# A change to a kernel

A Trainium2 kernel in raw Bass. Each change is traced through the code before it is run; then its result is given, and at the end why.

## The inputs

From the reference program:

~~~python
D_MODEL = 1024
BATCH = 1
SEQ = 256
DEPTH = 2
GRID_W = 64
CTX_LEN = 256
N_MIXERS = 2
N_RET_LAYERS = (DEPTH + 1) // 2
N_DIFF_LAYERS = DEPTH // 2
RET_HEADS = 4
RET_DK = D_MODEL // RET_HEADS
RET_DV = 2 * RET_DK
RET_CHUNK = 128
RET_IN = 2 * RET_HEADS * RET_DK + 3 * RET_HEADS * RET_DV
DIFF_HEADS = 8
DIFF_D = D_MODEL // (2 * DIFF_HEADS)
DIFF_Q_BLOCK = 128
FFN_HIDDEN = ((8 * D_MODEL // 3 + 127) // 128) * 128
CONV_W = 3
ROPE_BASE = 10000.0
EPS = 1e-6
DEPTH_2 = 1
HEAD_DIM = 64
N_HEADS_A = 8
N_HEADS_B = 8
D_A = N_HEADS_A * HEAD_DIM
D_B = N_HEADS_B * HEAD_DIM
N_IDX_HEADS = 8
IDX_DIM = 64
D_RNN = 512
N_RNN_BLOCKS = 8
RNN_BLOCK = D_RNN // N_RNN_BLOCKS
CONV_WIDTH = 4
LRU_C = 8.0
D_FF = 4 * D_MODEL
MOBA_BLOCK = 256
MOBA_TOPK = 3
DSA_MAX_TOPK = 256
Q_BLOCK = 128
N_BUCKETS = 32
MAX_DISTANCE = 128
N_BRANCHES = 3
N_ATTN_HEADS = N_HEADS_A + N_HEADS_B
NEG = -1e30
D_IN = sum(IN_SPLITS)
IN_OFFSETS = tuple(int(o) for o in np.cumsum(IN_SPLITS)[:-1])
def setup_inputs(seed=0):
    out = dict(first_inputs(seed))
    for name, value in second_inputs(seed + 1).items():
        if name != "x":
            out[name + "_2"] = value
    return out
def setup_inputs(seed=0):
    import zlib
    import numpy as np
    out = dict(_drawn_inputs(seed))
    spreads = {}
    factors = {'diff_lq1': 2.963,
     'diff_lk1': 4.29,
     'diff_lq2': 2.922,
     'diff_lk2': 3.953,
     'ffn_conv_b': 5.168,
     'b_r_2': 8.0,
     'b_i_2': 4.522}
    for name, (base, spread) in spreads.items():
        noise = np.random.default_rng([zlib.crc32(name.encode()), seed]).standard_normal(out[name].shape)
        drawn = base * np.exp(spread * noise) if base else spread * noise
        out[name] = __import__('jax').numpy.asarray(drawn.astype(out[name].dtype))
    for name, factor in factors.items():
        out[name] = (out[name] * factor).astype(out[name].dtype)
    return out
~~~

## The kernel

This version passes the check below. Parts that the changes do not touch are left out, as marked.

~~~python
import math
from contextlib import ExitStack
import numpy as np
import concourse.bass as bass
from concourse import mybir
ALU = mybir.AluOpType
ACT = mybir.ActivationFunctionType
AX = mybir.AxisListType
F32 = mybir.dt.float32
F32R = mybir.dt.float32r
BF16 = mybir.dt.bfloat16
P = 128
D = 1024
KD = D // P
SEQ, CTX = 256, 256
# ... lines 16 to 20 left out
FT = FH // P
DH, DD = 8, 64
# ... lines 23 to 28 left out
UNIT = 1024
# ... lines 30 to 104 left out
class Track:
    def __init__(self, eng):
        self.eng, self.n, self.i, self.per, self.start, self.last = eng, {}, None, {}, {}, None
# ... lines 108 to 110 left out
    def mark(self, ins, sem):
        ins.then_inc(sem, 1)
        self.n[sem.name] = self.n.get(sem.name, 0) + 1
        self.last = sem
    def settle(self):
        if self.last is not None:
            self.eng.wait_ge(self.last, self.value(self.last))
# ... lines 118 to 140 left out
def ds(i, n):
    return slice(i, i + n) if isinstance(i, int) else bass.ds(i, n)
def build(nc, a, out):
    ctx = ExitStack()
    with ctx:
        def sb(name, shape, dt=F32):
            return ctx.enter_context(nc.sbuf_tensor(name, shape, dt))
# ... lines 148 to 151 left out
        raw = sb("raw", [P, SLOTS, UNIT])
        wh = sb("wh", [P, SLOTS, UNIT], F32R)
        wl = sb("wl", [P, SLOTS, UNIT], F32R)
        uh = sb("uh", [P, KD, TOK], F32R)
        ul = sb("ul", [P, KD, TOK], F32R)
        ah = sb("ah", [P, SLOTS, TOK], F32R)
        al = sb("al", [P, SLOTS, TOK], F32R)
        c32 = sb("cvec", [P, KD, 32])
        picks = sb("pick", [P, 76])
        res = sb("res", [P, 4, D])
        junk = sb("junk", [P, D], BF16)
        ident = sb("ident", [P, P])
        kdif = sb("kdif", [P, 256])
        adas = sb("adas", [P, 2, 256])
        rows = sb("rows", [P, 5, P])
        gcol = sb("gcol", [P, 113])
        fcol = sb("fcol", [P, 104])
        fcol2 = sb("fcol2", [P, 88])
# ... lines 170 to 176 stand in the diff
        epsc = sb("epsc", [P, 1])
        spare = sb("spare", [1, 1])
        ARENA = 79 * 256
        arena = sb("arena", [P, ARENA])
        ps = ctx.enter_context(nc.psum_tensor("ps", [P, 8, 512], F32))
# ... lines 182 to 210 left out
        aring = area(71, 2, UNIT)
# ... lines 212 to 222 left out
        ah8, al8 = (v[:, :, :].rearrange("p j (k n) -> p (j k) n", k=2) for v in (ah, al))
# ... lines 224 to 229 left out
        dpt = area(60, 2, 4, SEQ)
        dy = area(38, 2, 2, P)
# ... lines 232 to 271 left out
        def blocks_of(nt, half, mine):
            if nt == 4:
                return [(b, c, half * 4 + b, c) for b in (2 * mine, 2 * mine + 1) for c in range(2)]
            return [(mine, c, half * 4 + 2 * mine + c, 0) for c in range(2)]
# ... lines 276 to 281 stand in the diff
        hi_done = sem("hi_done")
        lo_done = sem("lo_done")
        ak_hi, ak_lo = sem("ak_hi"), sem("ak_lo")
        unit_used = sem("unit_used")
# ... lines 286 to 288 left out
        act_own = sem("act_own")
        vec_own = sem("vec_own")
# ... lines 291 to 334 left out
        dscored, dmax_ready = sem("dscored"), sem("dmax_ready")
        dexp_done, dprob_ready = sem("dexp_done"), sem("dprob_ready")
        dprob_turned, dpt_ready = sem("dprob_turned"), sem("dpt_ready")
        dvalued, drms_done, dy_ready = sem("dvalued"), sem("drms_done"), sem("dy_ready")
        dy_turned, dyt_hi, dyt_lo = sem("dy_turned"), sem("dyt_hi"), sem("dyt_lo")
# ... lines 340 to 462 left out
        def _(pe):
            S, G, A = Count(), Count(), Count()
# ... lines 465 to 470 left out
            def three(o, lh, ll, rh, rl, first, last):
# ... lines 472 to 539 left out
            def turn_rows(batch, n, loads):
                pe.wait_ge(rows_loaded[batch], 16 * loads)
                begin_row()
                pe.transpose(ps[:, main, 0:n], rows[0:n, batch, :], ident[0:n, 0:n]).then_inc(turned, 1)
# ... lines 544 to 645 left out
            def turn_gate(q, half):
                pe.wait_ge(ada_taken, 5 + q)
                pe.transpose(ps[0:16, half + 3, 256:256 + P], gate_cols, ident[:, :]).then_inc(gate_turned, 1)
# ... lines 649 to 692 left out
            for h in range(RH):
# ... lines 694 to 719 left out
                for j in dense_tokens(side):
# ... lines 721 to 724 left out
                    elif j == 1:
# ... lines 726 to 729 left out
                    elif j == 2:
# ... lines 731 to 736 left out
                for j in dense_tokens(main):
# ... lines 738 to 740 left out
                    elif j == 1:
# ... lines 742 to 744 left out
                for j in dense_tokens(side):
# ... lines 746 to 750 left out
                    elif j == 1:
# ... lines 752 to 770 left out
            last = G.now()
            G.next()
            for s, j in project_rows(main, 0):
                if (s, j) == (0, 0):
                    pe.wait_ge(emptied, last)
                    attend(pb, BWD_READS, (0, 1), side)
                elif (s, j) == (0, 2):
                    pe.wait_ge(gated, 4 * RH - 1)
                    attend(pb, BWD_READS, (2, 3), side)
                elif (s, j) == (1, 1):
                    pe.wait_ge(gated, 4 * RH)
                    turn_y(0, side)
                elif (s, j) == (1, 2):
# ... lines 784 to 812 left out
            for i in range(11):
# ... lines 814 to 822 left out
                elif i in (4, 6, 8):
                    pe.wait_ge(ada_taken, 10 + i // 2)
                elif i == 9:
                    mods_emptied(9)
                for j in dense_features(half):
# ... lines 828 to 831 left out
                    elif i in (3, 5, 7) and j == 2:
                        turn_mods(6 + i // 2, other)
                    elif i == 8 and j == 1:
# ... lines 835 to 852 left out
            def project_parts(x_half, c_half):
# ... lines 854 to 874 left out
                for tiles in ((0, 1), (2, 3)):
                    for j in range(SLOTS):
# ... lines 877 to 884 left out
                        elif j == SLOTS - 1:
# ... lines 886 to 892 left out
            heads_v = 4 - heads_q
            def turn_qk(i):
                pe.wait_ge(qk_rot, RH + i + 1)
                for h in range(2):
                    for t in range(2):
                        pe.transpose(ps[:, heads_q, h * SEQ + t * P:h * SEQ + (t + 1) * P], dqk[:, t, h * P:(h + 1) * P], ident[:, :])
                for h in range(2):
                    for t in range(4):
                        mm = pe.transpose(ps[:, heads_q + 1 + h, t * P:(t + 1) * P],
                                          dqk[:, t, 256 + h * P:256 + (h + 1) * P], ident[:, :])
                mm.then_inc(dqk_turned, 1)
            def score(i, h, t):
# ... lines 905 to 940 stand in the diff
                g = G.next()
                if i:
                    pe.wait_ge(dqkt_ready, i)
                    if i > 1:
                        pe.wait_ge(dpt_ready, 2 * i - 2)
# ... lines 946 to 965 left out
            def project_v(i):
                g = G.next()
                if i:
                    pe.wait_ge(dexp_done, 4 * i)
                else:
                    pe.wait_ge(emptied, g - 1)
                for j in units():
                    for k in range(2):
                        f = 2 * j + k
                        for t in range(4):
                            mm = three(ps[:, heads_v + t, 0:256],
# ... lines 977 to 982 left out
            def attend_early(p, j):
                if j == 0:
                    if p:
                        values(p - 1)
                    score(p, 0, 0)
                elif j == 1:
                    score(p, 0, 1)
                    if p:
                        turn_dy(p - 1)
                elif j == 2:
                    score(p, 1, 0)
                    score(p, 1, 1)
            def project_heads():
                G.next()
                pe.wait_ge(dqkt_ready, DH // 2)
                pe.wait_ge(dpt_ready, DH - 2)
                for s in range(2):
# ... lines 1000 to 1012 stand in the diff
                                                   wh[:, j, c * 512:(c + 1) * 512], wl[:, j, c * 512:(c + 1) * 512], k == 0, k == KD - 1)
                                if 1 in z:
                                    mm.then_inc(unit_used, 1)
                                elif j == 3:
                                    mm.then_inc(rows_done, 1)
                                if not apart:
                                    yield k
            for i in range(DH // 2):
                for j in project_qk(i):
                    if i:
                        attend_early(i - 1, j)
                    elif j == 2:
                        pe.wait_ge(y_gated, 8)
                        turn_part(10, norm_b[1][2:4], heads_v)
                for j in project_v(i):
                    if j == 1:
                        turn_qk(i)
                    elif i and j == 2:
# ... lines 1031 to 1047 stand in the diff
                G.enter(i, 2)
                step_features(SEQ, fresh=True)
                step_features(SEQ)
            S.leave(5)
            G.leave(5)
# ... lines 1053 to 1075 left out
            def head_rows(h):
                return slice(64 * (h % 2), 64 * (h % 2) + 64), h // 2
            def turn_keys(half):
                for t in range(2):
                    mm = pe.transpose(ps[:, half, t * P:(t + 1) * P], ki2[:, t, :], ident[:, :])
# ... lines 1081 to 1088 left out
            def recurrent_gates(half):
                pe.wait_ge(mix_loaded, 64)
                pe.wait_ge(xcv_ready, 1)
                for z in range(2):
                    for b in range(8):
                        r, m = slice(64 * (b % 2), 64 * (b % 2) + 64), b // 2
# ... lines 1095 to 1106 left out
            def turn_probabilities(n, half):
                pe.wait_ge(prob_ready, n + 1)
                e = lg[:, n % 2, :]
                for x in range(4):
                    o = (x % 2) * SEQ
                    pe.transpose(ps[:, half + x // 2, o:o + P], e[:, 1024 + x * P:1024 + (x + 1) * P], ident[:, :])
                    pe.transpose(ps[:, half + x // 2, o + P:o + SEQ], e[:, x * SEQ:x * SEQ + P], ident[:, :])
                    mm = pe.transpose(ps[:, half + 2, x * P:(x + 1) * P], e[:, x * SEQ + P:(x + 1) * SEQ], ident[:, :])
# ... lines 1115 to 1143 left out
            for j, o in mix_step("f"):
# ... lines 1145 to 1147 left out
                elif j == 2:
# ... lines 1149 to 1156 left out
            for j, o in mix_step("f"):
# ... lines 1158 to 1160 left out
                elif j == 1:
                    pe.wait_ge(keys_ready, 1)
                    turn_probabilities(1, o)
                elif j == 2:
                    attend_values(1, o + 3)
            pe.wait_ge(yab_lo, 2)
            for j, o in mix_step("f"):
# ... lines 1168 to 1170 left out
                elif j == 2:
# ... lines 1172 to 1183 left out
            for j, o in mix_step("t"):
# ... lines 1185 to 1187 left out
                elif j == 2:
# ... lines 1189 to 1191 left out
            for j, o in mix_step("t"):
# ... lines 1193 to 1195 left out
                elif j == 2:
# ... lines 1197 to 1199 left out
            for j, o in mix_step("t"):
# ... lines 1201 to 1203 left out
                elif j == 1:
# ... lines 1205 to 1211 left out
            def rows_by_tile(half, lh8, ll8, kt, first, last, done):
                base = S.next() * SLOTS
                for t in range(2):
                    for j in range(SLOTS):
                        pe.wait_ge(lo_done, base + j + 1)
                        for c in range(2):
                            mm = three(ps[:, half + 2 * t + c, :], lh8[:, kt + j, t * P:(t + 1) * P], ll8[:, kt + j, t * P:(t + 1) * P],
                                       wh[:, j, c * 512:(c + 1) * 512], wl[:, j, c * 512:(c + 1) * 512],
                                       first and j == 0, last and j == SLOTS - 1)
                        if t:
                            mm.then_inc(unit_used, 1)
                        elif j == SLOTS - 1:
                            mm.then_inc(done, 1)
                        yield t, j
            def turn_merged(t, half):
                pe.wait_ge(merged, t + 1)
                for f in range(KD):
                    mm = pe.transpose(ps[:, half + 2 * t + f // 4, (f % 4) * P:(f % 4 + 1) * P],
                                      mg[:, 2 * t + f // 4, (f % 4) * P:(f % 4 + 1) * P], ident[:, :])
                mm.then_inc(mg_turned, 1)
            for kt in (0, 4):
                pe.wait_ge(yab_lo, 2 + kt // 2)
                hb = open_group()
                step_down(lambda t: hb + 2 * t, range(2), True, True, late=False, kt=kt, src=(ah8, al8))
# ... lines 1236 to 1246 left out
            for t, j in rows_by_tile(half, ctx_h, ctx_l, 0, True, False, wo_rows):
                if (t, j) == (0, 0):
                    turn_merged(1, 4 - half)
                elif (t, j) == (0, 3):
# ... lines 1251 to 1263 left out
        def _(act):
# ... lines 1265 to 1269 left out
            def split(size=UNIT, late=None, n=0, units=range(SLOTS)):
                s = W.next() if units[-1] == SLOTS - 1 else W.now()
                if late:
                    A.next()
                for j in units:
                    act.wait_ge(raw_loaded[j], s * 32 + 160)
                    if not (isinstance(s, int) and s == 0):
                        act.wait_ge(unit_used, s * SLOTS + (j - SLOTS + 1))
                    T.mark(act.activation(wh[:, j, 0:size], raw[:, j, 0:size], ACT.Copy), hi_done)
                    if late:
                        T.mark(act.activation(ah[:, j, 0:n], late(j), ACT.Copy), ak_hi)
# ... lines 1281 to 1295 left out
            def keep_ada(n, bank):
# ... lines 1297 to 1299 left out
                T.mark(act.activation(adas[:, n % 2, :], ps[:, bank, 0:256], ACT.Copy), ada_kept)
            def row_square(src, t, square, root, done):
                T.settle()
                T.mark(act.activation(junk[:, :], src, ACT.Square, scale=float(D) ** -0.5,
                                      accum_out=st[:, square + t:square + t + 1]), act_own)
                T.settle()
                T.mark(act.activation(st[:, root + t:root + t + 1], st[:, square + t:square + t + 1], ACT.Sqrt, bias=epsc[:, 0:1]), done)
            def apply_even(p, j, hb, x, k):
# ... lines 1308 to 1312 left out
                T.mark(act.activation(x[:, f, :], normed_out(hb, f), ACT.Identity, scale=acol[:, k, f:f + 1], bias=shift(k, f)), act_own)
                T.settle()
                act.wait_ge(part_odd, SLOTS * p + j + 1)
                T.mark(act.activation(uh[:, f:f + 2, k * SEQ:(k + 1) * SEQ], x[:, f:f + 2, :], ACT.Copy), part_hi)
            def split_rows(part, s, units):
                W.next() if units[-1] == SLOTS - 1 else None
                step = S_RETO + RH * part + s
                for j in units:
                    act.wait_ge(raw_loaded[j], step * 32 + 160)
                    act.wait_ge(unit_used, step * SLOTS + (j - SLOTS + 1))
# ... lines 1323 to 1328 stand in the diff
                        waits(t)
                    if T.last is not None:
                        T.settle()
                    T.mark(act.activation(junk[:, 0:width], src(t), ACT.Square, scale=float(width) ** -0.5,
                                          accum_out=st[:, cols[0] + t:cols[0] + t + 1]), act_own)
                T.settle()
                n = len(tiles)
                return act.activation(st[:, cols[1] + tiles[0]:cols[1] + tiles[0] + n],
                                      st[:, cols[0] + tiles[0]:cols[0] + tiles[0] + n], ACT.Sqrt, bias=epsc[:, 0:1])
            def norm_rows(nt, part):
# ... lines 1339 to 1342 left out
                for t in tiles:
                    if t % 2:
                        T.mark(act.activation(xn[:, t, :], res[:, t, :], ACT.Copy, scale=st[:, 8 + t:9 + t]), xn_act)
            rms_parts = [0]
            def prep(nt):
                norms[0] += 1
                act.wait_ge(acol_ready, norms[0])
                for half in range(2):
                    hb = group_full()
                    for b, c, f, k in blocks_of(nt, half, 0):
                        T.mark(act.activation(normed_block(nt, half, b, c), ps[:, hb + b, c * 256:(c + 1) * 256],
                                              ACT.Identity, scale=acol[:, k, f:f + 1], bias=shift(k, f)), act_own)
                    T.settle()
                    u, x = parts_of(uh, nt, half)
                    T.mark(act.activation(u[:, 0:2, :], x[:, 0:2, :], ACT.Copy), u_high)
                    halves[0] += 1
                    act.wait_ge(u_half, halves[0])
                    T.mark(act.activation(u[:, 2:4, :], x[:, 2:4, :], ACT.Copy), act_evac)
            def start_late(src, n, done):
# ... lines 1362 to 1365 left out
                for j in range(SLOTS):
                    T.mark(act.activation(ah[:, j, 0:n], src(j), ACT.Copy), ak_hi)
# ... lines 1368 to 1393 left out
            T.mark(act.activation(lgt[:, 2, :], lgt[:, 1, :], ACT.Exp, scale=-1.0), lg_exp)
            act.wait_ge(const_loaded, 16)
            act.wait_ge(lg_ready, 1)
            def take_qkt(n, half):
                act.wait_ge(qkt_turned, n + 1)
                T.mark(act.activation(qkt[:, 2 * (n % 2), :], ps[:, half, :], ACT.Copy), qkt_act)
            def take_y(n, half):
                act.wait_ge(y_turned, n + 1)
                h, o = n // 2, (n % 2) * SEQ
                T.mark(act.activation(yt[:, 4 * h:4 * h + 2, o:o + SEQ], ps[:, half, :].rearrange("p (f n) -> p f n", f=2), ACT.Copy), yt_act)
            def rms_attended(n, half):
                act.wait_ge(attended, n + 1)
                c = 16 + 6 * (n % 2)
                for t in range(2):
                    T.settle()
                    T.mark(act.activation(junk[:, 0:RDV], ps[:, half + t, :], ACT.Square, scale=float(RDV) ** -0.5,
                                          accum_out=st[:, c + t:c + t + 1]), act_own)
                T.settle()
                T.mark(act.activation(st[:, c + 2:c + 4], st[:, c:c + 2], ACT.Sqrt, bias=epsc[:, 0:1]), gate_rms)
            def keep_mods(q, half):
                act.wait_ge(ada_added, q + 1)
                act.wait_ge(ada_turned, 4 + q)
                T.mark(act.activation(adas[:, 0, :], ps[:, half + 3, 0:256], ACT.Copy), mods_kept)
            def keep_gate(q, half):
# ... lines 1418 to 1422 left out
                T.mark(act.activation(grow, ps[0:16, half + 3, 256:256 + P], ACT.Copy), gate_kept)
# ... lines 1424 to 1427 left out
            for h in range(RH):
# ... lines 1429 to 1440 left out
                T.mark(act.activation(qk[:, 2:4, :], ps[:, hb + 2:hb + 4, :], ACT.Copy), act_evac)
                split(units=range(3, 4))
                for z in range(2):
                    T.mark(act.activation(dec[:, z, :], kdist[:, z, :], ACT.Exp,
                                          scale=lgt[:, 4, h + 4 * z:h + 4 * z + 1]), (act_own, decay_exp)[z])
# ... lines 1446 to 1456 left out
                T.mark(act.activation(vres[:, 0:2, :], ps[:, hb:hb + 2, :], ACT.Copy), act_evac)
# ... lines 1458 to 1511 left out
            def project(source, n, after):
# ... lines 1513 to 1515 left out
                with act.Fori(0, 4) as i:
# ... lines 1517 to 1519 left out
                    split(UNIT, lambda j: source(i * 4 + (6 + j)), n)
# ... lines 1521 to 1545 left out
            def read_ffn(ft, n):
                p = par.base % 2
                hb = step_full()
                for m in range(2):
                    T.mark(act.activation(lin[:, p, m, 0:n], ps[:, hb + 2 + m, 0:n], ACT.Identity,
                                          scale=conv_col(n, ft + (FT + m)), bias=conv_col(n, ft + (3 * FT + m))),
                           (act_own, ffn_lin)[m])
# ... lines 1553 to 1555 left out
            for i in range(11):
# ... lines 1557 to 1565 left out
                elif i in (3, 5, 7):
# ... lines 1567 to 1569 left out
                elif i == 8:
# ... lines 1571 to 1573 left out
                elif i < 10:
                    split()
                else:
                    split(units=range(0, 3))
                    start_late(lambda j: hid[:, j, :], TOK, first + 2)
                    split(units=range(3, 4))
                read_ffn(2 * i, TOK)
# ... lines 1581 to 1586 stand in the diff
            split(units=range(0, 1))
            for n in (4, 5):
                square_h(n)
            split(units=range(1, 3))
# ... lines 1591 to 1604 left out
            T.mark(act.activation(lamt[:, 2:4], lamt[:, 0:2], ACT.Exp), lam_exp)
            heads_q = 4 * (par.base % 2)
            heads_v = 4 - heads_q
            def take_qk():
                step_full()
                T.mark(act.activation(dqk[:, 2:4, 256:512], ps[:, heads_q + 2:heads_q + 4, 256:512], ACT.Copy), act_evac)
            def take_v(i):
                step_full()
                T.mark(act.activation(dvs[i % 2][:, 0:2, :], ps[:, heads_v:heads_v + 2, 0:256], ACT.Copy), act_evac)
            def take_turned(i):
                act.wait_ge(dqk_turned, i + 1)
# ... lines 1616 to 1622 stand in the diff
                    T.mark(act.activation(dpr[:, h, 2 * c + t, :], ps[:, b + c, :], ACT.Exp, bias=st[:, 40 + o:41 + o],
                                          accum_out=st[:, 48 + o:49 + o]), (act_own, dexp_done)[c])
# ... lines 1625 to 1643 stand in the diff
                    rms_values(p - 1)
                split(size, units=range(0, 1))
                exponents(p, 0, 0)
                if p:
                    take_dy(p - 1)
                exponents(p, 0, 1)
                split(size, units=range(1, 2))
                exponents(p, 1, 0)
                exponents(p, 1, 1)
                split(size, units=range(2, 4))
            split(512)
            for i in range(DH // 2):
                if i:
                    attend_early(i - 1, 512)
                take_qk()
                split(units=range(0, 2))
                take_turned(i)
                split(units=range(2, 3))
                if i:
                    for h in range(2):
# ... lines 1664 to 1675 stand in the diff
            prep(2)
            first = par.now()
            with act.Fori(0, 5) as i:
                for c, n in ((W, 2), (S, 2), (par, 2), (F, 2)):
                    c.enter(i, n)
                T.enter(i, {hi_done: 8, act_evac: 2, act_own: 2, ffn_lin: 2})
# ... lines 1682 to 1686 left out
                c.leave(5)
            T.leave(5)
            split(units=range(0, 3))
            start_late(lambda j: hid2[:, j, :], SEQ, first + 2)
# ... lines 1691 to 1696 stand in the diff
            def read_half(dst):
                hb = step_full()
                T.mark(act.activation(dst[:, 0:2, :], ps[:, hb:hb + 2, 0:SEQ], ACT.Copy), act_evac)
            def read_values(dst):
                hb = step_full()
                T.mark(act.activation(dst, ps[:, hb, :], ACT.Copy), act_evac)
            def read_gate(c):
# ... lines 1704 to 1706 left out
                T.mark(act.activation(gates3[c // 2][:, :, c % 2, :], ps[:, hb:hb + 2, :], ACT.Tanh, scale=0.5), act_evac)
            def softmax(n, wide):
# ... lines 1709 to 1711 left out
                for x in range(4) if wide else range(4, 8):
                    c0, w = (x * SEQ, SEQ) if x < 4 else (1024 + (x - 4) * P, P)
                    T.mark(act.activation(e[:, c0:c0 + w], e[:, c0:c0 + w], ACT.Exp, bias=st[:, c + x:c + 1 + x],
                                          accum_out=st[:, c + 8 + x:c + 9 + x]), exp_done if x == 7 else act_own)
            def take_turned(n, half):
                act.wait_ge(prob_turned, n + 1)
                T.mark(act.activation(pts[:, 0:1024].rearrange("p (b n) -> p b n", b=2), ps[:, half:half + 2, :], ACT.Copy), pts_act)
            def take_values(n, bank):
                act.wait_ge(mix_valued, n + 1)
                T.mark(act.activation(ah8[:, 2 * n:2 * n + 2, :], ps[:, bank, :].rearrange("p (x n) -> p x n", x=2), ACT.Copy), yab_hi)
# ... lines 1722 to 1724 left out
            def take_recurrent(z, half):
                dst, b0 = ((rt, BR0), (it, BI0))[z]
                act.wait_ge(rnn_summed, 1)
                for m in range(4):
                    T.mark(act.activation(dst[:, m, :], ps[:, half + 2 * z + m // 2, (m % 2) * SEQ:(m % 2 + 1) * SEQ],
                                          ACT.Sigmoid, bias=gcol[:, b0 + m:b0 + m + 1]), rnn_taken if (z, m) == (1, 3) else act_own)
            def take_merged(t, half):
                act.wait_ge(mg_turned, t + 1)
                T.mark(act.activation(uh[:, :, SEQ + t * P:SEQ + (t + 1) * P],
                                      ps[:, half + 2 * t:half + 2 * t + 2, :].rearrange("p b (x n) -> p (b x) n", x=4), ACT.Copy, scale=0.5), mg_hi)
# ... lines 1735 to 1749 left out
            T.mark(act.activation(xcp, ps[:, hb:hb + 4, 0:SEQ], ACT.Copy), act_evac)
# ... lines 1751 to 1754 left out
            for m in range(4):
                T.mark(act.activation(xcv[:, m, :], xcp[:, m, :], ACT.Identity,
                                      scale=gcol[:, CW0 + 12 + m:CW0 + 13 + m], bias=gcol[:, CB0 + m:CB0 + m + 1]),
                       xc_lin if m == 3 else act_own)
# ... lines 1759 to 1768 left out
            for t in range(2):
                T.mark(act.activation(ki2[:, t, :].rearrange("p (z n) -> p z n", z=2),
                                      ps[:, hb + t, 0:64].unsqueeze(1).to_broadcast([P, 2, 64]), ACT.Copy), (act_own, act_evac)[t])
# ... lines 1772 to 1819 left out
            T.mark(act.activation(la, rt, ACT.Exp, scale=-1.0), act_own)
# ... lines 1821 to 1826 left out
            T.mark(act.activation(lt, lt, ACT.Sqrt), lru_root)
# ... lines 1828 to 1832 left out
            T.mark(act.activation(uh[:, 0:4, SEQ:TOK], gy, ACT.Copy), yc_hi)
# ... lines 1834 to 1839 left out
            take_merged(0, 4 - half)
            parts(2, 3)
            take_merged(1, 4 - half)
            par.base += 2
# ... lines 1844 to 1849 stand in the diff
                    split()
                wait_residual(part)
                norm_rows(2, part)
            prep(2)
# ... lines 1854 to 1872 left out
            with act.Fori(0, 7) as i:
# ... lines 1874 to 1876 left out
                split(UNIT, lambda j: hid3[:, i * 4 + (4 + j), :], SEQ)
# ... lines 1878 to 1886 left out
        def _(vec):
# ... lines 1888 to 1890 left out
            def split(size=UNIT, late=None, n=0, units=range(SLOTS)):
                s = W.next() if units[-1] == SLOTS - 1 else W.now()
                x = A.next() if late else None
                for j in units:
                    vec.wait_ge(hi_done, s * SLOTS + (j + 1))
                    T.mark(vec.tensor_tensor(wl[:, j, 0:size], raw[:, j, 0:size], wh[:, j, 0:size], ALU.subtract), lo_done)
                    if late:
                        vec.wait_ge(ak_hi, x * SLOTS + (j + 1))
                        T.mark(vec.tensor_tensor(al[:, j, 0:n], late(j), ah[:, j, 0:n], ALU.subtract), ak_lo)
# ... lines 1900 to 1932 left out
            def sum_unit(u):
# ... lines 1934 to 1938 left out
                for c in range(2):
                    o, w = sums[q][:, c, :], aring[:, u % 2, :]
                    if k:
                        ins = vec.scalar_tensor_tensor(out=o, in0=w, scalar=c32[:, k, c:c + 1], in1=o, op0=ALU.mult, op1=ALU.add)
# ... lines 1943 to 1955 left out
            def normalise_row(n, t, xn_t):
                vec.wait_ge(row_rms, n + 1)
                own(vec.reciprocal(st[:, 8 + t:9 + t], st[:, 4 + t:5 + t]))
                T.mark(vec.tensor_scalar(xn_t, res[:, t, :], st[:, 8 + t:9 + t], None, ALU.mult), xn_ready)
            def own(ins):
                T.mark(ins, vec_own)
                T.settle()
# ... lines 1963 to 1995 left out
            def norm_rows(nt, part, early=()):
# ... lines 1997 to 2001 left out
                T.mark(vec.reciprocal(st[:, 8 + tiles[0]:9 + tiles[-1]], st[:, 4 + tiles[0]:5 + tiles[-1]]), rstd_ready)
# ... lines 2003 to 2007 left out
            def prep(nt, gain0, scale0):
                for k in range(nt // 2):
                    if scale0 is None:
                        ins = vec.tensor_copy(acol[:, k, :], gcol[:, gain0:gain0 + 8])
                    else:
                        ins = vec.scalar_tensor_tensor(out=acol[:, k, :], in0=mcols(k, scale0, 8), scalar=1.0,
# ... lines 2014 to 2033 left out
            def log_sigmoid():
                vec.wait_ge(decay_loaded, 32)
                own(vec.tensor_copy(lgt[:, 0, 8:12], gcol[:, LAM0:LAM0 + 4]))
# ... lines 2037 to 2216 left out
            def project(source, n, nt, gate_dmas):
                T.settle()
                split(512, lambda j: source(4 + j // 2), n)
                with vec.Fori(0, 3) as i:
# ... lines 2221 to 2223 left out
                    split(UNIT, lambda j: source(i * 4 + (6 + j)), n)
# ... lines 2225 to 2228 left out
                split(UNIT, lambda j: source(18 + j), n)
# ... lines 2230 to 2238 left out
            def finish_rows(nt):
                halves = [4 * ((par.base + z) % 2) for z in range(nt // 2)]
                par.base += nt // 2
                for part in range(2):
# ... lines 2243 to 2245 left out
                    T.mark(vec.reciprocal(st[:, 8 + tiles[0]:9 + tiles[-1]], st[:, 4 + tiles[0]:5 + tiles[-1]]), vec_own)
# ... lines 2247 to 2276 left out
            def gate_row(n, half):
                vec.wait_ge(y_rms, n + 1)
                t = n % 4
                own(vec.reciprocal(st[:, 48 + t:49 + t], st[:, 44 + t:45 + t]))
# ... lines 2281 to 2304 left out
            for i in range(11):
# ... lines 2306 to 2313 left out
                elif i < 8:
# ... lines 2315 to 2330 left out
                elif i < 10:
# ... lines 2332 to 2357 left out
            for z in range(2):
                own(vec.tensor_tensor(lamq[:, z, :], lamq[:, z, :], lamq[:, 2 + z, :], ALU.mult))
                T.mark(vec.tensor_reduce(lamt[:, z:z + 1], lamq[:, z, :], AX.X, ALU.add), (vec_own, lam_dots)[z])
            vec.wait_ge(lam_exp, 1)
            own(vec.tensor_tensor(lamt[:, 4:5], lamt[:, 3:4], lamt[:, 2:3], ALU.subtract))
            own(vec.tensor_scalar(lamt[:, 4:5], lamt[:, 4:5], -LAM_INIT, None, ALU.add))
            own(vec.tensor_scalar(lamt[:, 5:6], gcol[:, SUB0:SUB0 + 1], 1.0 - LAM_INIT, None, ALU.mult))
            heads_q = 4 * (par.base % 2)
            heads_v = 4 - heads_q
# ... lines 2367 to 2381 left out
                tick(qk_rot)
                tick(emptied)
            def take_v(i):
                step_full()
# ... lines 2386 to 2392 stand in the diff
            def combine(i, h, t):
# ... lines 2394 to 2417 stand in the diff
                split(size, units=range(0, 1))
                if p:
                    scale_values(p - 1)
                combine(p, 0, 0)
                row_maxima(p, 0, 1)
                if p:
                    take_dy(p - 1)
                combine(p, 0, 1)
                split(size, units=range(1, 2))
                row_maxima(p, 1, 0)
                row_maxima(p, 1, 1)
                combine(p, 1, 0)
                combine(p, 1, 1)
                split(size, units=range(2, 4))
            split(512)
            for i in range(DH // 2):
                if i:
                    attend_early(i - 1, 512)
# ... lines 2436 to 2445 stand in the diff
            prep(2, 48, 32)
            with vec.Fori(0, 5) as i:
                for c, n in ((W, 2), (S, 2), (par, 2), (F, 2), (E, 2)):
                    c.enter(i, n)
# ... lines 2450 to 2481 left out
            def choose(rounds, last=False):
                T.settle()
                pick(rounds)
                if last:
# ... lines 2486 to 2513 left out
            def normalise(n):
# ... lines 2515 to 2517 left out
                own(vec.reciprocal(st[:, c + 8:c + 16], st[:, c + 8:c + 16]))
# ... lines 2519 to 2523 left out
            def take_values(n, bank):
                vec.wait_ge(yab_hi, n + 1)
                T.mark(vec.tensor_tensor(al8[:, 2 * n:2 * n + 2, :], ps[:, bank, :].rearrange("p (x n) -> p x n", x=2),
                                         ah8[:, 2 * n:2 * n + 2, :], ALU.subtract), yab_lo)
            def weigh(t, n, v):
                vec.wait_ge(idx_taken, 2 - t)
                own(vec.tensor_scalar(wk[:, t, 0:n], v[:, 0, :], wiw[:, t, 0:1], None, ALU.mult))
                for i in range(1, 8):
                    h = (i % 4) * 2 + i // 4
                    own(vec.scalar_tensor_tensor(out=wk[:, t, 0:n], in0=v[:, i, :], scalar=wiw[:, t, h:h + 1],
# ... lines 2534 to 2536 left out
                own(vec.scalar_tensor_tensor(out=wk[:, t, 0:n], in0=wk[:, t, 0:n], scalar=float(8 * HD) ** -0.5,
# ... lines 2538 to 2765 left out
        def _(pool):
# ... lines 2767 to 2777 left out
            pool.dma_start(ident[:, :], a["k_ident"]).then_inc(ident_loaded, 16)
# ... lines 2779 to 2781 left out
            pool.memset(epsc[:, :], EPS).then_inc(eps_set, 1)
# ... lines 2783 to 2872 left out
~~~

## The check

Each version is built for the chip and then run in the instruction-level simulator with its race detector on. The run must end, and the outputs must be finite and agree with the reference within bounds. A version can fail by a data race, a semaphore race, a deadlock, NaN or inf, wrong values, a read of memory that it has not written, or a refusal by the build. The simulator fills memory that was never written with NaN and refuses most reads of bytes that still belong to an earlier tile.

## Change 1, to the kernel above

~~~diff
--- before.py
+++ after.py
@@ -170,7 +170,7 @@
         mcol = sb("mcol", [P, 2, 2, 48])
         bcol = sb("bcol", [P, 96])
         acol = sb("acol", [P, 2, 8])
-        st = sb("st", [P, 72])
+        st = sb("st", [P, 80])
         lgt = sb("lgt", [P, 5, 12])
         lamt = sb("lamt", [P, 8])
         lamq = sb("lamq", [P, 4, DD])
@@ -276,6 +276,16 @@
         def normed_block(nt, half, b, c):
             x = parts_of(uh, nt, half)[1]
             return x[:, b, c * 256:(c + 1) * 256] if nt == 4 else x[:, 2 * b + c, :]
+        def score_bank(i, h, t):
+            return 0 if (h, t) == ((1, 1) if i == LAST else (1, 0)) else 2
+        LAST = DH // 2 - 1
+        def turned_bank(i, h):
+            return h if i == LAST else 0
+        def shares(i, o, n=1):
+            c = (72 if i == LAST else 56) + o
+            return st[:, c:c + n]
+        def value_bank(i, h):
+            return 2 + h if i == LAST else h
         def tiles_of(nt, part):
             return range(part * nt // 2, (part + 1) * nt // 2)
         raw_loaded = [sem(f"raw_loaded{j}") for j in range(SLOTS)]
@@ -905,36 +915,39 @@
                 if (h, t) == (0, 0):
                     pe.wait_ge(dqkt_ready, i + 1)
                     pe.wait_ge(emptied, values_group[0])
-                elif (h, t) != (1, 0):
-                    pe.wait_ge(dexp_done, 4 * i + h + t)
-                elif i:
-                    pe.wait_ge(dyt_lo, i)
-                b = heads_v if (h, t) == (1, 0) else heads_v + 2
+                elif score_bank(i, h, t) == 0:
+                    if i:
+                        pe.wait_ge(dyt_lo, i)
+                else:
+                    pe.wait_ge(dexp_done, 4 * i + (2 if (h, t) == (1, 0) else h + t))
+                b = heads_v + score_bank(i, h, t)
                 for c in range(2):
                     r = slice(64 * c, 64 * c + 64)
                     mm = pe.matmul(ps[:, b + c, :], dqt[r, h, t * P:(t + 1) * P], dkt[r, h, :], start=True, stop=True)
                 mm.then_inc(dscored, 1)
             def turn_dprob(i, h, b):
                 pe.wait_ge(dprob_ready, 4 * i + 2 * h + 2)
+                if i == LAST:
+                    pe.wait_ge(dexp_done, 4 * i + 3 + h)
                 for k in range(4):
                     for t in range(2):
                         c = (k % 2) * SEQ + t * P
                         mm = pe.transpose(ps[:, b + k // 2, c:c + P], dpr[:, h, t, k * P:(k + 1) * P], ident[:, :])
                 mm.then_inc(dprob_turned, 1)
-            def values(i):
-                pe.wait_ge(dpt_ready, 2 * i + 2)
+            def values(i, heads=range(2)):
+                pe.wait_ge(dpt_ready, 2 * i + heads[-1] + 1)
                 pe.wait_ge(emptied, values_group[0])
-                for h in range(2):
+                for h in heads:
                     for t in range(2):
                         for k in range(4):
-                            mm = pe.matmul(ps[:, heads_v + h, t * P:(t + 1) * P], dpt[:, h, k, t * P:(t + 1) * P],
+                            mm = pe.matmul(ps[:, heads_v + value_bank(i, h), t * P:(t + 1) * P], dpt[:, h, k, t * P:(t + 1) * P],
                                            dvs[i % 2][:, k, h * P:(h + 1) * P], start=k == 0, stop=k == 3)
                     mm.then_inc(dvalued, 1)
-            def turn_dy(i):
-                pe.wait_ge(dy_ready, 2 * i + 2)
-                for h in range(2):
+            def turn_dy(i, heads=range(2)):
+                pe.wait_ge(dy_ready, 2 * i + heads[-1] + 1)
+                for h in heads:
                     for t in range(2):
-                        mm = pe.transpose(ps[:, heads_v, h * SEQ + t * P:h * SEQ + (t + 1) * P], dy[:, h, t, :], ident[:, :])
+                        mm = pe.transpose(ps[:, heads_v + turned_bank(i, h), h * SEQ + t * P:h * SEQ + (t + 1) * P], dy[:, h, t, :], ident[:, :])
                 mm.then_inc(dy_turned, 1)
             values_group = [0]
             def project_qk(i):
@@ -1000,13 +1013,11 @@
                     base = S.next() * SLOTS
                     for half in (range(0, 2), range(2, 4)):
                         apart = s == 1 and half[0] == 2
-                        if apart:
-                            turn_dy(DH // 2 - 1)
                         for z in ((0,), (1,)) if apart else ((0, 1),):
                             for j in half:
                                 pe.wait_ge(lo_done, base + j + 1)
                                 k = 4 * s + j
-                                pe.wait_ge(dyt_lo, k // 2 + 1)
+                                pe.wait_ge(dyt_lo, LAST + 1 + k % 2 if apart else k // 2 + 1)
                                 for t in z:
                                     for c in range(2):
                                         mm = three(ps[:, heads_q + 2 * t + c, :], ah8[:, k, t * P:(t + 1) * P], al8[:, k, t * P:(t + 1) * P],
@@ -1031,17 +1042,24 @@
                         pe.wait_ge(dqkt_ready, i + 1)
                         for h in range(2):
                             turn_dprob(i - 1, h, heads_q + 2 * h)
-            last = DH // 2 - 1
+            score(LAST, 0, 0)
+            values(LAST - 1)
+            score(LAST, 0, 1)
             for k in project_heads():
-                if k < 4:
-                    attend_early(last, k)
+                if k == 1:
+                    turn_dy(LAST - 1)
+                    score(LAST, 1, 0)
+                    score(LAST, 1, 1)
+                elif k == 2:
+                    turn_dprob(LAST, 0, heads_v + 2)
+                elif k == 3:
+                    turn_dprob(LAST, 1, heads_v)
+                    values(LAST, range(0, 1))
                 elif k == 4:
-                    pe.wait_ge(dexp_done, 4 * last + 3)
-                    turn_dprob(last, 0, heads_v)
-                else:
-                    pe.wait_ge(dexp_done, 4 * last + 4)
-                    turn_dprob(last, 1, heads_v + 2)
-                    values(last)
+                    values(LAST, range(1, 2))
+                    turn_dy(LAST, range(0, 1))
+                elif k == 5:
+                    turn_dy(LAST, range(1, 2))
             turn_normed(2)
             with pe.Fori(0, 5) as i:
                 S.enter(i, 2)
@@ -1323,6 +1341,9 @@
                     T.mark(act.activation(wh[:, j, :], raw[:, j, :], ACT.Copy), hi_done)
                     o = part * SEQ
                     T.mark(act.activation(ah[:, j, o:o + SEQ], yt[:, 4 * s + j, o:o + SEQ], ACT.Copy), ak_hi)
+            def roots_next():
+                T.settle()
+                T.mark(act.activation(st[:, 71:72], epsc[:, 0:1], ACT.Sqrt), act_own)
             def rms(tiles, src, width, cols, waits=None):
                 for t in tiles:
                     if waits:
@@ -1581,6 +1602,7 @@
             project(lambda k: hid[:, k, :], TOK, par.now())
             shift0[0] = 0
             layer[0] = 1
+            roots_next()
             act.wait_ge(rows_done, 1)
             for t in range(2):
                 square_y(t, side)
@@ -1616,7 +1638,7 @@
                 T.mark(act.activation(dqt, ps[:, heads_q, :].rearrange("p (h n) -> p h n", h=2), ACT.Copy, scale=DD ** -0.5), act_own)
                 T.mark(act.activation(dkt, ps[:, heads_q + 1:heads_q + 3, :], ACT.Copy), dqkt_ready)
             def exponents(i, h, t):
-                b = heads_v if (h, t) == (1, 0) else heads_v + 2
+                b = heads_v + score_bank(i, h, t)
                 act.wait_ge(dmax_ready, 4 * i + 2 * h + t + 1)
                 for c in range(2):
                     o = 4 * h + 2 * t + c
@@ -1625,19 +1647,29 @@
             def take_dprob(i, h, b):
                 act.wait_ge(dprob_turned, 2 * i + h + 1)
                 T.mark(act.activation(dpt[:, h, :, :], ps[:, b:b + 2, :].rearrange("p b (k n) -> p (b k) n", k=2), ACT.Copy), dpt_ready)
-            def rms_values(i):
-                for h in range(2):
+            def square_values(i, heads=range(2)):
+                for h in heads:
                     act.wait_ge(dvalued, 2 * i + h + 1)
                     for t in range(2):
                         o = 2 * h + t
                         T.settle()
-                        T.mark(act.activation(junk[:, 0:P], ps[:, heads_v + h, t * P:(t + 1) * P], ACT.Square,
-                                              scale=st[:, 56 + 2 * o:57 + 2 * o], accum_out=st[:, 16 + o:17 + o]), act_own)
-                T.settle()
-                T.mark(act.activation(st[:, 20:24], st[:, 16:20], ACT.Sqrt, scale=1.0 / P, bias=epsc[:, 0:1]), drms_done)
-            def take_dy(i):
-                act.wait_ge(dy_turned, i + 1)
-                T.mark(act.activation(ah8[:, 2 * i:2 * i + 2, :], ps[:, heads_v, :].rearrange("p (h n) -> p h n", h=2), ACT.Copy,
+                        T.mark(act.activation(junk[:, 0:P], ps[:, heads_v + value_bank(i, h), t * P:(t + 1) * P], ACT.Square,
+                                              scale=shares(i, 2 * o), accum_out=st[:, 16 + o:17 + o]), act_own)
+            def root_values(heads=range(2)):
+                T.settle()
+                c = slice(2 * heads[0], 2 * heads[-1] + 2)
+                T.mark(act.activation(st[:, 20:24][:, c], st[:, 16:20][:, c], ACT.Sqrt, scale=1.0 / P, bias=epsc[:, 0:1]), drms_done)
+            def exponents_next():
+                T.settle()
+                T.mark(act.activation(st[:, 70:71], epsc[:, 0:1], ACT.Exp), act_own)
+            def rms_values(i):
+                square_values(i)
+                root_values()
+            def take_dy(i, heads=range(2)):
+                act.wait_ge(dy_turned, i + heads[-1] + 1 if i == LAST else i + 1)
+                k, o = 2 * i + heads[0], heads[0] * SEQ
+                n = len(heads)
+                T.mark(act.activation(ah8[:, k:k + n, :], ps[:, heads_v + turned_bank(i, heads[0]), o:o + n * SEQ].rearrange("p (h n) -> p h n", h=n), ACT.Copy,
                                       scale=lamt[:, 5:6]), dyt_hi)
             def attend_early(p, size):
                 if p:
@@ -1664,12 +1696,26 @@
                         take_dprob(i - 1, h, heads_q + 2 * h)
                 split(units=range(3, 4))
                 take_v(i)
-            last = DH // 2 - 1
-            attend_early(last, UNIT)
+            exponents(LAST, 0, 0)
+            square_values(LAST - 1)
+            exponents(LAST, 0, 1)
+            root_values()
+            exponents_next()
+            split(units=range(0, 1))
+            take_dy(LAST - 1)
+            exponents(LAST, 1, 0)
+            exponents(LAST, 1, 1)
+            roots_next()
+            split(units=range(1, 2))
+            take_dprob(LAST, 0, heads_v + 2)
+            split(units=range(2, 3))
+            take_dprob(LAST, 1, heads_v)
+            split(units=range(3, 4))
             for h in range(2):
-                take_dprob(last, h, heads_v + 2 * h)
-            rms_values(last)
-            take_dy(last)
+                square_values(LAST, range(h, h + 1))
+                root_values(range(h, h + 1))
+            for h in range(2):
+                take_dy(LAST, range(h, h + 1))
             S.base += 2
             finish_rows(2)
             shift0[0] = 24
@@ -1691,6 +1737,7 @@
             split(units=range(3, 4))
             read_ffn(20, SEQ)
             project(lambda k: hid2[:, k, :], SEQ, par.now())
+            roots_next()
             finish_rows(2)
             shift0[0] = None
             prep(2)
@@ -1844,6 +1891,7 @@
             split()
             S.base += 2
             par.next()
+            roots_next()
             for part in range(2):
                 rows_full(part)
                 if part:
@@ -2386,7 +2434,7 @@
                 T.mark(vec.tensor_copy(dvs[i % 2][:, 2:4, :], ps[:, heads_v + 2:heads_v + 4, 0:256]), vec_own)
                 close()
             def row_maxima(i, h, t):
-                b, o = heads_v if (h, t) == (1, 0) else heads_v + 2, 40 + 4 * h + 2 * t
+                b, o = heads_v + score_bank(i, h, t), 40 + 4 * h + 2 * t
                 vec.wait_ge(dscored, 4 * i + 2 * h + t + 1)
                 T.settle()
                 T.mark(vec.tensor_reduce(st[:, o:o + 2], ps[:, b:b + 2, :], AX.X, ALU.max, negate=True), dmax_ready)
@@ -2394,24 +2442,28 @@
                 o = 4 * h + 2 * t
                 vec.wait_ge(dexp_done, 4 * i + 2 * h + t + 1)
                 T.settle()
-                own(vec.reciprocal(st[:, 56 + o:58 + o], st[:, 48 + o:50 + o]))
+                own(vec.reciprocal(shares(i, o, 2), st[:, 48 + o:50 + o]))
                 own(vec.scalar_tensor_tensor(out=st[:, 64 + o // 2:65 + o // 2], in0=st[:, 48 + o:49 + o], scalar=lamt[:, 4:5],
-                                             in1=st[:, 57 + o:58 + o], op0=ALU.mult, op1=ALU.mult))
+                                             in1=shares(i, o + 1), op0=ALU.mult, op1=ALU.mult))
                 T.mark(vec.scalar_tensor_tensor(out=dpr[:, h, t, :], in0=dpr[:, h, 2 + t, :], scalar=st[:, 64 + o // 2:65 + o // 2],
                                                 in1=dpr[:, h, t, :], op0=ALU.mult, op1=ALU.add), dprob_ready)
-            def scale_values(i):
-                vec.wait_ge(drms_done, i + 1)
-                T.settle()
-                own(vec.reciprocal(st[:, 24:28], st[:, 20:24]))
-                for h in range(2):
+            def scale_values(i, heads=range(2)):
+                vec.wait_ge(drms_done, i + heads[-1] + 1 if i == LAST else i + 1)
+                T.settle()
+                c = slice(2 * heads[0], 2 * heads[-1] + 2)
+                own(vec.reciprocal(st[:, 24:28][:, c], st[:, 20:24][:, c]))
+                for h in heads:
                     for t in range(2):
                         o = 2 * h + t
-                        T.mark(vec.tensor_scalar(dy[:, h, t, :], ps[:, heads_v + h, t * P:(t + 1) * P], st[:, 56 + 2 * o:57 + 2 * o],
+                        T.mark(vec.tensor_scalar(dy[:, h, t, :], ps[:, heads_v + value_bank(i, h), t * P:(t + 1) * P],
+                                                 shares(i, 2 * o),
                                                  st[:, 24 + o:25 + o], ALU.mult, ALU.mult), (vec_own, dy_ready)[t])
-            def take_dy(i):
-                vec.wait_ge(dyt_hi, i + 1)
-                T.mark(vec.scalar_tensor_tensor(out=al8[:, 2 * i:2 * i + 2, :], in0=ps[:, heads_v, :].rearrange("p (h n) -> p h n", h=2),
-                                                scalar=lamt[:, 5:6], in1=ah8[:, 2 * i:2 * i + 2, :],
+            def take_dy(i, heads=range(2)):
+                vec.wait_ge(dyt_hi, i + heads[-1] + 1 if i == LAST else i + 1)
+                k, o = 2 * i + heads[0], heads[0] * SEQ
+                n = len(heads)
+                T.mark(vec.scalar_tensor_tensor(out=al8[:, k:k + n, :], in0=ps[:, heads_v + turned_bank(i, heads[0]), o:o + n * SEQ].rearrange("p (h n) -> p h n", h=n),
+                                                scalar=lamt[:, 5:6], in1=ah8[:, k:k + n, :],
                                                 op0=ALU.mult, op1=ALU.subtract), dyt_lo)
             def attend_early(p, size):
                 row_maxima(p, 0, 0)
@@ -2436,10 +2488,22 @@
                 take_qk()
                 split()
                 take_v(i)
-            last = DH // 2 - 1
-            attend_early(last, UNIT)
-            scale_values(last)
-            take_dy(last)
+            row_maxima(LAST, 0, 0)
+            combine(LAST, 0, 0)
+            row_maxima(LAST, 0, 1)
+            combine(LAST, 0, 1)
+            scale_values(LAST - 1)
+            split(units=range(0, 1))
+            take_dy(LAST - 1)
+            row_maxima(LAST, 1, 0)
+            row_maxima(LAST, 1, 1)
+            combine(LAST, 1, 0)
+            combine(LAST, 1, 1)
+            split(units=range(1, 4))
+            for h in range(2):
+                scale_values(LAST, range(h, h + 1))
+            for h in range(2):
+                take_dy(LAST, range(h, h + 1))
             S.base += 2
             take_gates(2, 2)
             finish_rows(2)
~~~

### Trace

1. Hunks in order.
- `st` grows from 72 to 80 columns.
- New helpers: `score_bank`, `LAST` (3), `turned_bank`, `shares`, `value_bank`.
- PE: `score`, `turn_dprob`, `values` and `turn_dy` take new banks, waits and head subsets. `project_heads` loses its inner `turn_dy` and changes its `dyt_lo` wait. The final driver is reordered.
- ACT: `roots_next` (column 71) is added in three places. `exponents` takes its bank from the helper. `rms_values` is split into `square_values` and `root_values`; `exponents_next` (column 70) is added; `take_dy` works per head; the last pair is reordered.
- DVE: `row_maxima`, `combine`, `scale_values` and `take_dy` follow the same scheme, and the last pair is reordered.

2. Space: with TOK taken as 512, the printed tensors sum to about 209,132 bytes before the change: arena 80896, raw/wh/wl 49152, uh/ul 32768, ah/al 16384, res 16384, the rest 13548. The new sum is 209,164. The Trainium skill's SBUF page leaves about 208 KiB, so about 3,700 bytes remain. Lines 148 to 151 are left out, but the change itself adds only 32 bytes.

3. Do pairs 0 to 2 keep their behaviour? `score_bank` gives 0 for (1,0) and 2 otherwise, as before. The `score` waits are `dexp_done` 4i+1 for (0,1), 4i+2 for (1,1), and `dyt_lo` i for (1,0). These equal the old ones. `values` waits 2i+2, `turn_dy` 2i+2, and the shares stay at column 56. Pairs 0 to 2 are unchanged.

4. Pair 3 scores, banks relative to heads_v. (0,0) writes 2,3 after `emptied`. `values(2)` writes 0,1. (0,1) writes 2,3 after `dexp_done` 13. (1,0) writes 2,3 after 14, when (0,1)'s exponentials have been read. (1,1) writes 0,1 after `dyt_lo` 3. Bank 0 held the turned dy of pair 2, read by ACT and then by DVE before `dyt_lo` 3. Is bank 1 free? It held `values(2)` for h=1, and `turn_dy(2)` already waited for `dy_ready` 6, marked after DVE's last read of it. ACT's squares preceded that through `drms_done` 3. No overlap on a bank.

5. Probability transposes. `turn_dprob(3,0,heads_v+2)` waits for `dprob_ready` 14 and `dexp_done` 15: dpr for h=0 is combined, and (1,0) has left banks 2,3. `turn_dprob(3,1,heads_v)` waits for 16 and 16: (1,1) has left 0,1. Could overwriting `dpt` disturb `values(2)`? ACT waits for `dprob_turned` 7, incremented behind those matmuls; the skill's TensorE page states that matmuls complete in program order.

6. Late values. `values(3,[0])` waits for `dpt_ready` 7, so banks 2,3 have been read, and writes bank 2. `values(3,[1])` waits for 8 and writes bank 3. ACT squaring bank 2 overlaps PE in bank 3 only. DVE scaling h=0 follows `drms_done` 4, marked after ACT left bank 2. `turn_dy(3,[0])` writes bank 0 and `[1]` bank 1; both were freed by `dpt_ready` 8. The reads use bank h at offset h*256, exactly where the transposes wrote.

7. Do the counts agree with per-head increments? Pair 2 leaves `dy_turned`, `drms_done`, `dyt_hi` and `dyt_lo` at 3. Pair 3 takes each to 4 and 5. The waits `i + heads[-1] + 1` give 3+0+1=4 and 3+1+1=5. PE's tail waits `LAST + 1 + k % 2`: k=6 gives 4, k=7 gives 5, matching ah8 rows 6 and 7. For k=4,5, `k // 2 + 1` is 3. `dy_ready` waits are 7 and 8, with one mark per head. All agree.

8. Why do the shares move? DVE now runs `combine(3,0,0)` and `combine(3,0,1)` before `scale_values(2)`, while ACT's `square_values(2)` may still read 56..63. `c = (72 if i == LAST else 56) + o` places pair 3 in 72..79. That closes the hazard. ACT reads them only after `dvalued` 7 or 8, which follows `dprob_ready` 14 or 16, and `own` waited for the reciprocals before those.

9. Other scratch. Columns 16..23 for pair 3 are written per head. ACT reaches them after `dy_turned` 3, hence after `dy_ready` 6, hence after DVE read 20:24. DVE's rewrite of `dy` follows `drms_done` 4, which follows PE's `turn_dy(2)`. The sums at 48.. are rewritten after `dmax_ready` 13, and `row_maxima` settles DVE first.

10. Deadlock? The weights for s=0 were split in trip i=3; the final splits make s=1, and unit j needs `unit_used` for k=j.
- PE: scores and `values(2)`, k0, k1, `turn_dy(2)`, scores (1,0) and (1,1), k2, turn 0, k3, turn 1, `values(3,[0])`, k4, `values(3,[1])`, `turn_dy(3,[0])`, k5, `turn_dy(3,[1])`, tail.
- ACT: exponentials, roots, unit 0 (needs k0), `take_dy(2)` (needs the turn after k1), exponentials (1,0) and (1,1), unit 1 (k1), `take_dprob` 0 (after k2), unit 2, `take_dprob` 1 (after k3), unit 3, squares.
- DVE: unit 0 needs only ACT's unit 0. Then it takes dy and the maxima, combines, and splits units 1 to 3.

PE's score (1,1) needs `dyt_lo` 3, which comes from DVE's `take_dy(2)` behind its unit 0; ACT does that unit before its own `take_dy(2)`, and k0 has gone by. `dprob_ready` 16 does not depend on units 1 to 3. k4 needs `lo_done` for unit 0, already given. `turn_dy(3,[0])` needs DVE past units 1 to 3, whose last unit needs only k3 and `take_dprob` 1. No cycle is found.

11. Split bookkeeping: ACT's ranges 0:1, 1:2, 2:3, 3:4 and DVE's 0:1, 1:4 each advance `W` once, on the range ending in 3. The step index holds.

12. Table preloads. `roots_next` and `exponents_next` settle, read `epsc` (already a bias in earlier row norms) and write columns 71 and 70. Other users of these columns could sit in omitted lines; no printed line shows one with fixed indices. Both calls stand outside `Fori` bodies, so the per-trip counts given to `T.enter` hold. `act_own` is incremented by ACT through `T.mark`, which keeps its count.

13. After the pair: the tail has waited for `dyt_lo` 5, so banks 0,1 are free, and `dy_ready` 8 frees 2,3 before `turn_normed`. `rows_done` and `unit_used` increments stand unchanged. Operand shapes `[P,1,256]` match on both sides of each per-head `take_dy`.

14. Weighing: the riskiest new access is score (1,1) into banks 0,1 while pair 2's output is still being turned; `pe.wait_ge(dyt_lo, i)` closes it, with `dy_ready` 6 ahead of it for bank 1. The residual doubt is an omitted user of columns 70 and 71. The forecast is that the version passes.

Verdict before the run: it passes the check (chance of passing: 87 in 100).

### Result

The version passed the check. It also gave the right result on a Trainium2 chip.

## Why change 1 passed

A near version failed with a data race:

~~~text
RaceCondition: Single-core race (core 0)
READ(st) without proper synchronization with prior op WRITE(st) which is DVE instruction #921, but this READ is only synchronized with DVE instructions through #920.
Prior Instruction I-13699 : DVE Reciprocal wait:S[dmax_ready]>=13 out=[dt.float32@st_set+56:[[72, 128], [1, 2]]] in=[dt.float32@st_set+48:[[72, 128], [1, 2]]]  update:S[vec_own]++1
Current Instruction I-10763 : ACT Activation wait:S[dexp_done]>=13 out=[dt.bfloat16@junk_set:[[1024, 128], [1, 128]], dt.float32@st_set+16:[[72, 128], [1, 1]]] in=[dt.float32@ps_set:[[4096, 128], [1, 128]], 0, dt.float32@st_set+56:[[72, 128], [1, 1]], 0] func=ActivationFunctionType.Square  update:S[act_own]++1
~~~

From that version to this one (the hunks that bear on the fault; 3 others are left out):

~~~diff
--- before.py
+++ after.py
@@ -171,5 +171,5 @@
         bcol = sb("bcol", [P, 96])
         acol = sb("acol", [P, 2, 8])
-        st = sb("st", [P, 72])
+        st = sb("st", [P, 80])
         lgt = sb("lgt", [P, 5, 12])
         lamt = sb("lamt", [P, 8])
@@ -280,4 +280,9 @@
             return 0 if (h, t) == ((1, 1) if i == LAST else (1, 0)) else 2
         LAST = DH // 2 - 1
+        def turned_bank(i, h):
+            return h if i == LAST else 0
+        def shares(i, o, n=1):
+            c = (72 if i == LAST else 56) + o
+            return st[:, c:c + n]
         def value_bank(i, h):
             return 2 + h if i == LAST else h
@@ -1650,5 +1655,5 @@
                         T.settle()
                         T.mark(act.activation(junk[:, 0:P], ps[:, heads_v + value_bank(i, h), t * P:(t + 1) * P], ACT.Square,
-                                              scale=st[:, 56 + 2 * o:57 + 2 * o], accum_out=st[:, 16 + o:17 + o]), act_own)
+                                              scale=shares(i, 2 * o), accum_out=st[:, 16 + o:17 + o]), act_own)
             def root_values(heads=range(2)):
                 T.settle()
@@ -2438,7 +2443,7 @@
                 vec.wait_ge(dexp_done, 4 * i + 2 * h + t + 1)
                 T.settle()
-                own(vec.reciprocal(st[:, 56 + o:58 + o], st[:, 48 + o:50 + o]))
+                own(vec.reciprocal(shares(i, o, 2), st[:, 48 + o:50 + o]))
                 own(vec.scalar_tensor_tensor(out=st[:, 64 + o // 2:65 + o // 2], in0=st[:, 48 + o:49 + o], scalar=lamt[:, 4:5],
-                                             in1=st[:, 57 + o:58 + o], op0=ALU.mult, op1=ALU.mult))
+                                             in1=shares(i, o + 1), op0=ALU.mult, op1=ALU.mult))
                 T.mark(vec.scalar_tensor_tensor(out=dpr[:, h, t, :], in0=dpr[:, h, 2 + t, :], scalar=st[:, 64 + o // 2:65 + o // 2],
                                                 in1=dpr[:, h, t, :], op0=ALU.mult, op1=ALU.add), dprob_ready)
@@ -2452,5 +2457,5 @@
                         o = 2 * h + t
                         T.mark(vec.tensor_scalar(dy[:, h, t, :], ps[:, heads_v + value_bank(i, h), t * P:(t + 1) * P],
-                                                 st[:, 56 + 2 * o:57 + 2 * o],
+                                                 shares(i, 2 * o),
                                                  st[:, 24 + o:25 + o], ALU.mult, ALU.mult), (vec_own, dy_ready)[t])
             def take_dy(i, heads=range(2)):
~~~

The easiest place to break was column 56 of `st`. The last pair now issues `square_values(LAST - 1)` after `exponents(LAST, 0, 0)` on ACT. DVE's `combine(LAST, 0, 0)` waits only for `dexp_done` 4·3+0+0+1 = 13, which that exponential supplies, so nothing orders its reciprocal against ACT's squares for pair 2.

The near version kept both pairs at 56. Its message names the pair: the DVE Reciprocal writing `st_set+56` after `dmax_ready` 13, and the ACT Square taking its scale from `st_set+56` after `dexp_done` 13. The rule, from the message, is that a read must be synchronized with the earlier write.

Here `c = (72 if i == LAST else 56) + o` puts pair 3 in 72 to 79 of the widened `st`. Pair 2's shares in 56 to 63 then stay intact for both `square_values(LAST - 1)` and `scale_values(LAST - 1)`. The latter comes after two combines of pair 3 on DVE, so shared columns would likely also have given it wrong shares for head 0 (not run).

In the kernel before change 1, ACT ran `rms_values(p - 1)` before `exponents(p, 0, 0)`, and DVE ran `scale_values(p - 1)` before `combine(p, 0, 0)`. Waiting for 13 therefore stood behind every old read by ACT, and `T.settle()` in `combine` behind DVE's own.

The trace in hindsight. The forecast was right. Step 8 decided it: it found the early combine against pair 2's squares and closed the hazard with the move to 72, which the near run confirms. Step 14 ranked score (1,1) as riskier; the near run's failure lay in the shares.

Step 1 is false in "added in three places": the diff adds `roots_next()` in four, one of them inside the reordered last pair. Step 6 is false in "overlaps PE in bank 3 only": after `dvalued` 7 PE also runs k = 4 into the `heads_q` banks, so those can overlap too. Step 3's "Pairs 0 to 2 are unchanged" holds for waits, banks and columns only: the order changes, since pair 2's values and squares now come after pair 3's first scores and exponentials. Step 8 is too wide in setting `combine(3,0,1)` beside squares that may still be reading: it waits for `dexp_done` 14, which ACT gives in `exponents(LAST, 0, 1)` after `square_values(LAST - 1)`, so only `combine(3,0,0)` could race with them. None of these changes the result.

Step 2 took TOK as 512, and step 12 left users of columns 70 and 71 to omitted lines. The pass shows no fault from either in this run.

To carry over. When work of the next iteration is moved ahead of the previous one's readers, list every small scratch column that both use and find the wait that orders the new write after the old reads; if none does, check that the two have separate columns.
